# A change to a kernel

A Trainium2 kernel in raw Bass. Each change is traced through the code before it is run; then its result is given, and at the end why.

## The inputs

From the reference program:

~~~python
D_MODEL = 1024
BATCH = 1
SEQ = 1024
DEPTH = 1
DEC_BATCH = 8
DEC_SEQ = 8
PAST_LEN = 2048
PAGE_SIZE = 128
HEAD_DIM = 64
N_ATT_HEADS = 12
ATT_WIDTH = N_ATT_HEADS * HEAD_DIM
CONV_WIDTH = D_MODEL - ATT_WIDTH
MIX_WIDTH = ATT_WIDTH + CONV_WIDTH
CONV_K = 31
DILATED_BRANCHES = ((128, 1), (512, 4), (2048, 16))
MAX_WINDOW = 2048
N_BUCKETS = 32
MAX_EXACT = N_BUCKETS // 2
MAX_DISTANCE = 2048
N_MEM = 256
X_HEADS = 4
X_HEAD_DIM = D_MODEL // X_HEADS
D_FF = -(-(8 * D_MODEL) // (3 * 256)) * 256
EPS = 1e-6
ATT_SCALE = HEAD_DIM ** -0.5
X_SCALE = X_HEAD_DIM ** -0.5
kernel_name = 'hybrid_dilated_conformer_decoder_step'
_drawn_inputs = setup_inputs
def setup_inputs(seed: int = 0) -> dict:
    key = jax.random.key(seed)
    ks = jax.random.split(key, 32)
    f32 = jnp.float32
    buf_len = min(MAX_WINDOW, PAST_LEN)
    def nrm(k, shape, scale=1.0):
        return jax.random.normal(k, shape, f32) * scale
    def gain(k, shape):
        return 1.0 + 0.05 * jax.random.normal(k, shape, f32)
    return {
        'x_prompt': nrm(ks[0], (BATCH, SEQ, D_MODEL)),
        'x_sample': nrm(ks[1], (DEC_BATCH, DEC_SEQ, D_MODEL)),
        'mem_prompt': nrm(ks[2], (BATCH, N_MEM, D_MODEL)),
        'cache_win_k': nrm(ks[3], (DEPTH, DEC_BATCH, buf_len, N_ATT_HEADS, HEAD_DIM)),
        'cache_win_v': nrm(ks[4], (DEPTH, DEC_BATCH, buf_len, N_ATT_HEADS, HEAD_DIM)),
        'cache_conv': nrm(ks[5], (DEPTH, DEC_BATCH, CONV_K - 1, CONV_WIDTH), 0.5),
        'cache_mem_k': nrm(ks[6], (DEPTH, DEC_BATCH, N_MEM, X_HEADS, X_HEAD_DIM)),
        'cache_mem_v': nrm(ks[7], (DEPTH, DEC_BATCH, N_MEM, X_HEADS, X_HEAD_DIM)),
        'rpb_table': nrm(ks[8], (N_BUCKETS, N_ATT_HEADS), 0.5),
        'norm_mix_g': gain(ks[9], (DEPTH, D_MODEL)),
        'w_in': nrm(ks[10], (DEPTH, D_MODEL, 3 * ATT_WIDTH + 2 * CONV_WIDTH), D_MODEL ** -0.5),
        'conv_w': nrm(ks[11], (DEPTH, CONV_K, CONV_WIDTH), CONV_K ** -0.5),
        'conv_b': nrm(ks[12], (DEPTH, CONV_WIDTH), 0.02),
        'conv_ln_g': gain(ks[13], (DEPTH, CONV_WIDTH)),
        'conv_ln_b': nrm(ks[14], (DEPTH, CONV_WIDTH), 0.02),
        'w_out': nrm(ks[15], (DEPTH, MIX_WIDTH, D_MODEL), MIX_WIDTH ** -0.5),
        'norm_x_g': gain(ks[16], (DEPTH, D_MODEL)),
        'norm_mem_g': gain(ks[17], (DEPTH, D_MODEL)),
        'w_xq': nrm(ks[18], (DEPTH, D_MODEL, X_HEADS * X_HEAD_DIM), D_MODEL ** -0.5),
        'w_xk': nrm(ks[19], (DEPTH, D_MODEL, X_HEADS * X_HEAD_DIM), D_MODEL ** -0.5),
        'w_xv': nrm(ks[20], (DEPTH, D_MODEL, X_HEADS * X_HEAD_DIM), D_MODEL ** -0.5),
        'w_xo': nrm(ks[21], (DEPTH, X_HEADS * X_HEAD_DIM, D_MODEL), (X_HEADS * X_HEAD_DIM) ** -0.5),
        'norm_ffn_g': gain(ks[22], (DEPTH, D_MODEL)),
        'w_ffn_gate': nrm(ks[23], (DEPTH, D_MODEL, D_FF), D_MODEL ** -0.5),
        'w_ffn_up': nrm(ks[24], (DEPTH, D_MODEL, D_FF), D_MODEL ** -0.5),
        'w_ffn_down': nrm(ks[25], (DEPTH, D_FF, D_MODEL), D_FF ** -0.5),
        'norm_final_g': gain(ks[26], (D_MODEL,)),
    }
def setup_inputs(seed=0):
    import zlib
    import numpy as np
    out = dict(_drawn_inputs(seed))
    spreads = {}
    factors = {'conv_b': 4.631, 'conv_ln_g': 2.787, 'conv_ln_b': 8.0, 'norm_x_g': 8.0}
    for name, (base, spread) in spreads.items():
        noise = np.random.default_rng([zlib.crc32(name.encode()), seed]).standard_normal(out[name].shape)
        drawn = base * np.exp(spread * noise) if base else spread * noise
        out[name] = __import__('jax').numpy.asarray(drawn.astype(out[name].dtype))
    for name, factor in factors.items():
        out[name] = (out[name] * factor).astype(out[name].dtype)
    return out
~~~

## The kernel

This version passes the check below. Parts that the changes do not touch are left out, as marked.

~~~python
import math
from contextlib import ExitStack
import numpy as np
import concourse.bass as bass
from concourse import mybir
F32 = mybir.dt.float32
F32R = mybir.dt.float32r
ALU = mybir.AluOpType
ACT = mybir.ActivationFunctionType
AX = mybir.AxisListType
P = 128
D = 1024
KC = D // P
TP = 1024
NB, NI = 8, 8
TS = NB * NI
T = TP + TS
QT = TP // P
# ... lines 19 to 21 left out
HD, NH = 64, 12
AW = HD * NH
CW = D - AW
# ... lines 25 to 27 left out
NM = 256
XH, XD = 4, 256
# ... lines 30 to 38 left out
KT = FAR + NEAR
# ... lines 40 to 46 left out
    use = n // 2 + 1
# ... lines 48 to 50 left out
def layer_step(nc, A):
    ctx = ExitStack()
    with ctx:
        def sem(name):
            return ctx.enter_context(nc.semaphore(name))
        def sb(name, shape, dt=F32, where=ctx):
            return where.enter_context(nc.sbuf_tensor(name, shape, dt))
        bank = [ctx.enter_context(nc.psum_tensor(f"bank{i}", [P, 512], F32)) for i in range(8)]
        xT = sb("xT", [P, KC, T])
        def weight_slot(i, where=ctx):
# ... lines 61 to 63 left out
        ident = sb("ident", [P, P])
# ... lines 65 to 68 left out
        eps = sb("eps", [P, 1])
        s_new = ExitStack()
        q_blk = sb("q_blk", [P, PAIRS, NB, 32], where=s_new)
# ... lines 72 to 77 stand in the diff
        y_conv = xT[:, PAIRS:KC, :]
        s0 = ExitStack()
        x_work = sb("x_work", [P, 4, D], where=s0)
        g_mix = sb("g_mix", [P, D], where=s0)
# ... lines 82 to 138 left out
        s2.close()
        s_kv.close()
        halves = [d_strip[:, i * D:(i + 1) * D] for i in range(2)]
        for i in range(2):
            flat = kb[i][:, :, :, :].rearrange("p b t c -> p (b t c)")
            halves += [flat[:, 0:D], flat[:, D:2 * D]]
        x_again = halves + [strip[i][:, 0:D] for i in range(2)] + [kt2[:, :, :].rearrange("p g n -> p (g n)")]
# ... lines 146 to 151 stand in the diff
        s3m = ExitStack()
        mk_T = sb("mk_T", [P, KC, NM], where=s3m)
        mv_nat = sb("mv_nat", [P, 2, D], where=s3m)
        def norm_tools(where, tag):
            return dict(sq=[sb(f"sq{i}{tag}", [P, T], where=where) for i in range(2)],
                        acc=sb(f"acc{tag}", [P, T], where=where),
# ... lines 158 to 166 left out
        s3b = ExitStack()
        qx_s = sb("qx_s", [P, KC, TS], where=s3b)
        qx = sb("qx", [P, KC, TP], where=s3b)
        s3b.close()
        s3n = ExitStack()
        tools_x = norm_tools(s3n, "x")
        m_stat = sb("m_stat", [P, 6], where=s3n)
        m_ssq, m_rms, m_rinv = m_stat[:, 0:2], m_stat[:, 2:4], m_stat[:, 4:6]
# ... lines 175 to 194 stand in the diff
        act_hi = sb("act_hi", [P, 2, T], F32R, s4)
        act_lo = sb("act_lo", [P, 2, T], F32R, s4)
        gated = sb("gated", [P, 2, T], where=s4)
        f_th = sb("f_th", [P, T], where=s4)
        f_in = sb("f_in", [P, T], where=s4)
        factor = sb("factor", [P, T], where=s4)
        s4.close()
        s3.close()
# ... lines 203 to 205 left out
        N_OUT = FIRST_QKV + 3 * PAIRS
        M_TILES = [("O", 0), ("O", 1), ("O", 2), ("M", 0), ("O", 3), ("M", 1), ("O", 4), ("M", 2), ("O", 5), ("M", 3),
# ... lines 208 to 210 left out
        def m_place(kind, j):
            i = M_TILES.index((kind, j))
            return i % 3, i // 3 + 1 + (N_OUT // 2 if i % 3 < 2 else 0)
        def beside(j):
            return next(tile for tile in M_TILES[M_TILES.index(("M", j)) + 1:] if tile[0] != "M")
        def turned_beside(tile):
            return [j for j in range(2 * KC) if beside(j) == tile]
        N_XO = N_OUT + len(M_TILES) - len(M_TILES[2::3])
# ... lines 219 to 223 left out
        w_used = [sem(f"w_used{i}") for i in range(3)]
# ... lines 225 to 243 left out
        dve_step = sem("dve_step")
# ... lines 245 to 303 left out
        mk_out = sem("mk_out")
        xq_ready = sem("xq_ready")
        xq_done = sem("xq_done")
        xs_ready = sem("xs_ready")
        xmx_done = sem("xmx_done")
        xe_done = sem("xe_done")
        xn_done = sem("xn_done")
        xt_turned = sem("xt_turned")
        xt_done = sem("xt_done")
# ... lines 313 to 334 stand in the diff
        f_gated = sem("f_gated")
        f_silu = sem("f_silu")
        f_whole = sem("f_whole")
# ... lines 338 to 345 left out
        def proj_products(slot, rhs_hi, rhs_lo, groups, banks, chunks=KC):
# ... lines 347 to 413 left out
        VALUE_DMAS = 10
        def member(u, g):
            return 2 * (u // 4) + g // 2, 2 * (u % 4) + g % 2
# ... lines 417 to 422 stand in the diff
            def hold(s, value):
                sp_.wait_ge(s, value)
                sp_.sem_inc(tick, 1)
            def load_w(n, src):
                slot, use = weight_turn(n)
                if n >= 2:
                    sp_.wait_ge(w_ready[slot], use - 1)
                sp_.dma_start(w_raw[slot][:, :].rearrange("p (k c) -> p k c", c=P), src)\
                   .then_inc(w_loaded[slot], 16)
            def w_cols(w, c0):
                return w[:, c0:c0 + P].rearrange("(k p) c -> p k c", p=P)
            x_p, x_s = A["x_prompt"], A["x_sample"]
            def load_x(t):
                if t < QT:
                    sp_.dma_start(x_nat[t], x_p[t * P:(t + 1) * P, :]).then_inc(x_in[t], 16)
                else:
                    sp_.dma_start(x_nat[t][0:TS, :], x_s).then_inc(x_in[t], 16)
            load_x(0)
            sp_.dma_start(g_mix[:, :], A["norm_mix_g"].partition_broadcast(P)).then_inc(gmix_loaded, 16)
# ... lines 442 to 450 left out
            sp_.dma_start(vec_nat[0:TAPS, :], A["conv_w"]).then_inc(vec_loaded, 16)
            for r, name in ((32, "conv_b"), (33, "conv_ln_g"), (34, "conv_ln_b")):
                sp_.dma_start(vec_nat[r:r + 1, :], A[name]).then_inc(vec_loaded, 16)
            for r, name in ((0, "norm_x_g"), (8, "norm_ffn_g"), (16, "norm_final_g")):
                sp_.dma_start(gain_nat[r:r + KC, :], A[name]).then_inc(vec_loaded, 16)
# ... lines 456 to 547 left out
            def load_x_again(t):
                rows, src = (P, x_p[t * P:(t + 1) * P, :]) if t < QT else (TS, x_s)
                sp_.dma_start(x_again[t][0:rows, :], src).then_inc(x_loaded[t // 3], 16)
            def load_m(i):
                kind, j = M_TILES[i]
# ... lines 553 to 613 left out
            for t in range(2):
                sp_.dma_start(mn[t], A["mem_prompt"][t * P:(t + 1) * P, :]).then_inc(m_in, 16)
            sp_.wait_ge(sr_done, 3 * UNITS)
            sp_.dma_start(g_mem, A["norm_mem_g"].partition_broadcast(P)).then_inc(m_in, 16)
            for i in range(5, len(M_TILES)):
                load_m(i)
            def load_w_at(n, i, per, src):
                slot, use = weight_turn(n, i, per)
# ... lines 622 to 642 stand in the diff
                              .rearrange("(k p) c -> p k c", p=P))
            def load_gate_up(n, i, batch=None, of_values=0):
                for k, name in enumerate(("w_ffn_gate", "w_ffn_up") * 2):
                    if i is None:
                        load_w(n + k, w_cols(A[name], (k // 2) * P))
                    else:
                        load_w_at(n + k, i, 6, A[name][:, bass.ds((2 * i + (2 + k // 2)) * P, P)]
# ... lines 650 to 673 left out
            for t in range(QT + 1):
                sp_.wait_ge(y_done[0], t + 1)
                sp_.wait_ge(y_done[1], t + 1)
                rows, dst = (P, A["out_yp"][t * P:(t + 1) * P, :]) if t < QT else (TS, A["out_ys"])
                sp_.dma_start(dst, y_nat[t][0:rows, :]).then_inc(stored, 16)
            sp_.wait_ge(mk_out, 16)
# ... lines 680 to 683 left out
        def _(pool):
# ... lines 685 to 751 left out
        def _(pe):
            pe.wait_ge(pool_step, 5)
            def turn_x(t):
                rows = P if t < QT else TS
# ... lines 756 to 1072 left out
            def project_out(j):
                def free(g):
# ... lines 1075 to 1094 left out
            def project_q(j):
                def free(g):
# ... lines 1097 to 1100 left out
                    else:
                        pe.wait_ge(xq_done, 3 * (j - 2) + g + 1)
# ... lines 1103 to 1112 left out
            for kind, j in M_TILES:
                if kind == "O":
                    project_out(j)
                elif kind == "M":
                    project_memory(j)
# ... lines 1118 to 1124 stand in the diff
                    if v >= 2:
                        pe.wait_ge(xe_done, v - 1)
                    for c in range(2):
# ... lines 1128 to 1140 stand in the diff
                    u = v - 3
                    hf = u // 4
# ... lines 1143 to 1208 stand in the diff
            def gate_up(n, i=None):
                for k in range(4):
# ... lines 1211 to 1229 left out
                    last.then_inc(w_used[slot], 1)
# ... lines 1231 to 1269 left out
        def _(act):
            act.wait_ge(pool_step, 5)
            act.activation(first_root[:, :], eps[:, :], ACT.Sqrt)
            for t in range(QT + 1):
                rows, at = (P if t < QT else TS), slice(t, t + 1)
                act.wait_ge(x_in[t], 16)
                act.activation(squares_of_x[0:rows, :], x_nat[t][0:rows, :], ACT.Square,
                               accum_out=ssq[0:rows, at]).then_inc(x_rms, 1)
                act.wait_ge(x_rms, 2 * t + 1)
                act.activation(rms[0:rows, at], ssq[0:rows, at], ACT.Sqrt, bias=eps[0:rows, 0:1],
                               scale=1.0 / D).then_inc(x_rms, 1)
# ... lines 1281 to 1303 left out
            def read_kv(c, which, j):
# ... lines 1305 to 1312 left out
                full = min(t1, QT)
# ... lines 1314 to 1318 left out
            def swish_half(c):
                for g, (t0, n) in enumerate(GROUPS):
                    act.wait_ge(ln_step, 10 + 3 * c + g + 1)
                    act.activation(ln_sq[:, c, t0:t0 + n], y_conv[:, c, t0:t0 + n], ACT.Identity,
                                   bias=half_vec[:, c, 1:2], scale=half_vec[:, c, 0:1]).then_inc(ln_act, 1)
# ... lines 1324 to 1344 left out
            def turned_p(d):
                for i in range(5):
                    src, free = filled("P", d, i)
# ... lines 1348 to 1351 left out
            def softmax(d):
                for e in range(4):
                    h, s = e % 2, e // 2
                    act.wait_ge(nm_ready, 4 * d + e + 1)
                    act.activation(sp[:, h, segment(d, s)], sp[:, h, segment(d, s)], ACT.Exp, bias=nmax[:, h, s:s + 1],
                                   accum_out=rsum[:, h, s:s + 1]).then_inc(ex_done, 1)
# ... lines 1358 to 1361 left out
            def turned_sample_p(u):
                for i, (t0, t1) in enumerate(NEW_TILES):
                    src, free = filled("PS", u, i)
                    full = min(t1, KT)
# ... lines 1366 to 1418 left out
            def root(tools, turn):
                act.wait_ge(n_sum, turn + 1)
                for a, z, n in ((0, QT, P), (QT, QT + 1, TS)):
                    act.activation(tools["rms"][0:n, a:z], bank[7][0:n, a:z], ACT.Sqrt, bias=eps[0:n, 0:1],
                                   scale=1.0 / D).then_inc(n_rms, 1)
            def memory_hi(t):
                for j in range(2):
                    act.wait_ge(m_turned, 2 * t + j + 1)
                    act.activation(m_hi[:, 4 * j:4 * j + 4, t * P:(t + 1) * P],
                                   bank[6 + j][:, :].rearrange("p (k n) -> p k n", k=4), ACT.Copy).then_inc(m_hi_done, 1)
            def read_memory(j):
                slot, use = m_place("M", j)
                act.wait_ge(w_used[slot], use)
# ... lines 1432 to 1442 left out
            for g, (t0, n) in enumerate(GROUPS):
                act.wait_ge(r_added, 3 * KC + 3 + g + 1)
                for k in range(KC):
                    act.activation(g_hi[:, k, t0:t0 + n], xT[:, k, t0:t0 + n], ACT.Copy,
                                   scale=gains[:, k:k + 1]).then_inc(n_hi, 1)
            square(tools_x, 0, KC // 2 - 1, 1)
            for kind, j in M_TILES[M_TILES.index(("O", KC - 1)):]:
                if kind == "M":
# ... lines 1451 to 1513 stand in the diff
            square(tools_f, 1, KC // 2 - 1, 0)
            for g, (t0, n) in enumerate(GROUPS):
                act.wait_ge(r_added, 57 + g + 1)
                for k in range(KC):
                    act.activation(g_hi[:, k, t0:t0 + n], xT[:, k, t0:t0 + n], ACT.Copy,
                                   scale=gains[:, KC + k:KC + k + 1]).then_inc(fn_hi, 1)
# ... lines 1520 to 1530 left out
            def act_hi_parts(i=None):
                if i is not None:
                    act.wait_ge(d_added, 24 * i + 26)
                for ch in range(2):
                    act.wait_ge(f_whole, ch + 1 if i is None else 2 * i + (ch + 3))
                    act.activation(act_hi[:, ch, :], gated[:, ch, :], ACT.Copy).then_inc(f_hi, 1)
# ... lines 1537 to 1550 left out
            for t in range(QT + 1):
# ... lines 1552 to 1555 left out
                act.activation(y_nat[t][0:n, 0:512], (bank[0], bank[2])[t % 2][0:n, :], ACT.Copy,
                               scale=tools_f["rinv"][0:n, t:t + 1])\
                   .then_inc(y_done[0], 1)
        @block.vector
        def _(dve):
# ... lines 1561 to 1576 left out
            for t in range(QT + 1):
                rows, at = (P if t < QT else TS), slice(t, t + 1)
# ... lines 1579 to 1927 left out
            for j in range(KC - 1):
# ... lines 1929 to 1932 left out
                if j == 0:
                    dve.wait_ge(m_in, 48)
                    dve.wait_ge(m_step, 4)
                    dve.reciprocal(m_rinv, m_rms).then_inc(m_step, 1)
                    dve.wait_ge(m_step, 5)
                    for t in range(2):
                        dve.scalar_tensor_tensor(out=mn[t], in0=mn[t], scalar=m_rinv[:, t:t + 1], in1=g_mem,
                                                 op0=ALU.mult, op1=ALU.mult).then_inc(m_step, 1)
                add_square(tools_x, 0, j // 2, j % 2)
                if j == 1:
                    for t in range(2):
                        for i in range(2):
                            dve.wait_ge(m_hi_done, 2 * t + i + 1)
                            at = (slice(None), slice(4 * i, 4 * i + 4), slice(t * P, (t + 1) * P))
                            dve.tensor_tensor(m_lo[at], bank[6 + i][:, :].rearrange("p (k n) -> p k n", k=4),
                                              m_hi[at].bitcast(F32), ALU.subtract).then_inc(m_lo_done, 1)
            for m in turned_beside(("O", KC - 1)):
                read_mem(m)
            for g, (t0, n) in enumerate(GROUPS):
                add_out_group(KC - 1, g)
                for k in range(KC):
                    dve.wait_ge(n_hi, KC * g + k + 1)
                    dve.scalar_tensor_tensor(out=g_lo[:, k, t0:t0 + n], in0=xT[:, k, t0:t0 + n],
                                             scalar=gains[:, k:k + 1], in1=g_hi[:, k, t0:t0 + n].bitcast(F32),
                                             op0=ALU.mult, op1=ALU.subtract).then_inc(n_lo, 1)
# ... lines 1958 to 1966 left out
            read_q(0)
            for j in range(1, KC):
# ... lines 1969 to 1983 stand in the diff
                    dve.reciprocal(xrr[:, at], xrs[:, at]).then_inc(xn_done, 1)
# ... lines 1985 to 2038 stand in the diff
            add_square(tools_f, 1, KC // 2 - 1, 0)
            for g, (t0, n) in enumerate(GROUPS):
                add_group(N_XO, 1, KC // 2 - 1, 1, g)
                for k in range(KC):
                    dve.wait_ge(fn_hi, KC * g + k + 1)
                    dve.scalar_tensor_tensor(out=g_lo[:, k, t0:t0 + n], in0=xT[:, k, t0:t0 + n],
                                             scalar=gains[:, KC + k:KC + k + 1],
                                             in1=g_hi[:, k, t0:t0 + n].bitcast(F32), op0=ALU.mult, op1=ALU.subtract)\
# ... lines 2047 to 2054 left out
            def gate(n, i=None):
                base, first_ch = (0, 0) if i is None else (4, 2)
                at = lambda v, per: v if i is None else per * i + v
                for ch in range(2):
                    for k in range(2):
                        slot, use = weight_turn(n + 2 * ch + k, i, 6)
                        for g, (t0, w) in enumerate(GROUPS):
# ... lines 2062 to 2064 left out
                            else:
                                dve.wait_ge(w_used[slot], use)
                            if k == 0:
                                if ev > 3:
                                    dve.wait_ge(f_silu, at(ev - 3, 6))
                                dve.tensor_tensor(f_in[:, t0:t0 + w], bank[g][:, 0:w], factor[:, t0:t0 + w],
                                                  ALU.mult).then_inc(f_gate, 1)
                            else:
                                out = gated[:, ch, t0:t0 + w]
                                dve.wait_ge(f_silu, at(ev, 6))
                                dve.scalar_tensor_tensor(out=out, in0=out, scalar=0.5, in1=bank[3 + g][:, 0:w],
                                                         op0=ALU.mult, op1=ALU.mult).then_inc(f_gated, 1)
# ... lines 2077 to 2178 left out
~~~

## The check

Each version is built for the chip and then run in the instruction-level simulator with its race detector on. The run must end, and the outputs must be finite and agree with the reference within bounds. A version can fail by a data race, a semaphore race, a deadlock, NaN or inf, wrong values, a read of memory that it has not written, or a refusal by the build. The simulator fills memory that was never written with NaN and refuses most reads of bytes that still belong to an earlier tile.

## Change 1, to the kernel above

~~~diff
--- before.py
+++ after.py
@@ -72,6 +72,11 @@
         ks_nat = sb("ks_nat", [TS, AW], where=s_new)
         vs_nat = sb("vs_nat", [P, AW], where=s_new)
         s_new.close()
+        s_mem = ExitStack()
+        c_slots = [sb("c_slot0", [P, 8, NM], where=s_mem)]
+        cs = [sb(f"cs{i}", [P, NM], where=s_mem) for i in range(2)]
+        cp_T = [sb(f"cp_T{i}", [P, 2, P], where=s_mem) for i in range(2)]
+        s_mem.close()
         weight_slots.append(weight_slot(2))
         w_raw, w_hi, w_lo = zip(*weight_slots)
         q_T = [xT[:, c, 0:TP] for c in range(PAIRS)]
@@ -146,6 +151,12 @@
         kt_flat = kt01[:, :, :].rearrange("p g n -> p (g n)")
         mn = [kt_flat[:, 0:D], kt_flat[:, D:2 * D]]
         g_mem = d_row[:, 0:D]
+        s_last = ExitStack()
+        sb("over_hi", [P, 6, T], where=s_last)
+        c_slot3 = sb("c_slot3", [P, 8, NM], where=s_last)
+        sb("over_lo", [P, 8 * T - 8 * NM], where=s_last)
+        ckt = [sb(f"ckt{i}", [P, 512], where=s_last) for i in range(4)]
+        s_last.close()
         s3 = ExitStack()
         g_hi = sb("g_hi", [P, KC, T], F32R, s3)
         g_lo = sb("g_lo", [P, KC, T], F32R, s3)
@@ -175,20 +186,21 @@
         s3n.close()
         s3a.close()
         s3c = ExitStack()
+        c_slots += [sb(f"c_slot{i}", [P, 8, NM], where=s3c) for i in (1, 2)] + [c_slot3]
+        xp_T = [sb(f"xp_T{i}", [P, 2, 512], where=s3c) for i in range(2)]
+        sb("over_keys", [P, 2 * NM], where=s3c)
+        cq = sb("cq", [P, XH, 2, 4, 32], where=s3c)
+        sb("over_factor", [P, TS], where=s3c)
+        sb("over_queries", [P, KC, T], where=s3c)
         xp = [sb(f"xp{i}", [P, NM], where=s3c) for i in range(2)]
-        xp_T = [sb(f"xp_T{i}", [P, 2, 512], where=s3c) for i in range(2)]
         xmx = sb("xmx", [P, 2], where=s3c)
         xm = sb("xm", [P, 2], where=s3c)
         xrs = sb("xrs", [P, 2], where=s3c)
         xrr = sb("xrr", [P, 2], where=s3c)
-        ckt = [sb(f"ckt{i}", [P, 512], where=s3c) for i in range(2)]
-        cq_pad = [sb(f"cq_pad{i}", [P, 320], where=s3c) for i in range(2)]
-        cs = [sb(f"cs{i}", [P, NM], where=s3c) for i in range(2)]
-        cp_T = [sb(f"cp_T{i}", [P, 2, P], where=s3c) for i in range(2)]
-        c_out = [sb(f"c_out{i}", [P, D], where=s3c) for i in range(2)]
         c_stat = sb("c_stat", [P, 2, 4], where=s3c)
         s3c.close()
-        c_kv = [qx[:, 2 * i:2 * i + 2, :] for i in range(4)]
+        c_slots.append(qx[:, 0:2, :].rearrange("p a (n c) -> p (a n) c", c=NM))
+        c_out = [qx[:, 2, i * XD:(i + 1) * XD] for i in range(2)]
         s3m.close()
         s4 = ExitStack()
         tools_f = norm_tools(s4, "f")
@@ -313,22 +325,16 @@
         xv_ready = sem("xv_ready")
         xv_hi = sem("xv_hi")
         xv_lo = sem("xv_lo")
-        c_in = [sem(f"c_in{i}") for i in range(4)]
+        c_in = [sem(f"c_in{i}") for i in range(5)]
         cq_ready = sem("cq_ready")
-        ct_turned = [sem(f"ct_turned{i}") for i in range(2)]
-        ct_done = [sem(f"ct_done{i}") for i in range(2)]
+        xf_full = [sem(f"xf_full{i}") for i in range(2)]
+        xf_free = [sem(f"xf_free{i}") for i in range(2)]
         cs_ready = sem("cs_ready")
         c_act = sem("c_act")
         c_dve = sem("c_dve")
-        c_turned = sem("c_turned")
-        co_ready = sem("co_ready")
-        co_done = [sem(f"co_done{i}") for i in range(2)]
-        co_turned = sem("co_turned")
         co_hi = sem("co_hi")
-        co_lo = sem("co_lo")
-        def own_head(h):
-            return bank[h // 2][:, 256 * (h % 2):256 * (h % 2) + 256]\
-                .rearrange("p (c b r) -> p c b r", c=2, b=4)[:, :, :, NI * h:NI * h + NI]
+        def own_head(h, src):
+            return src[:, 0:2 * P].rearrange("p (c b r) -> p c b r", c=2, b=4)[:, :, :, NI * h:NI * h + NI]
         f_ready = sem("f_ready")
         f_tanh = sem("f_tanh")
         f_gate = sem("f_gate")
@@ -417,6 +423,29 @@
         def member_columns(g):
             return slice(P * (g // 2), P * (g // 2) + P)
         NEW_TILES = ((0, 4), (4, 8), (8, 11))
+        XU = XH * QT
+        def beside_step(v):
+            n, odd = divmod(v, 2)
+            parts = []
+            if not odd and 1 <= n <= 8:
+                parts.append(("S", n - 1, 0))
+            if not odd and n in (5, 9):
+                parts.append(("C", n // 9, 0))
+            if n < 8:
+                parts += [("K", n, 2 * odd), ("K", n, 2 * odd + 1)]
+            elif n < 16:
+                parts.append(("W" if odd else "V", n - 8, 0))
+            return parts
+        XFILL = {}
+        for v in range(XU):
+            for part in beside_step(v):
+                if part[0] != "S":
+                    XFILL[part] = len(XFILL)
+        def xfill(kind, n, i=0):
+            f = XFILL[kind, n, i]
+            return bank[5 + f % 2], f % 2, f // 2
+        def c_place(kind, n):
+            return (n % 4, n // 4 + 1) if kind == "K" else ((4, 0, 1, 2)[n % 4], n // 4 + (3 if n % 4 else 1))
         block = ctx.enter_context(nc.Block())
         @block.sync
         def _(sp_):
@@ -622,21 +651,42 @@
                 hold(w_ready[slot], use - 1)
                 sp_.dma_start(w_raw[slot][:, :].rearrange("p (k c) -> p k c", c=P), src)\
                    .then_inc(w_loaded[slot], 16)
+            def load_c(kind, n):
+                e, h = divmod(n, XH)
+                slot = c_place(kind, n)[0]
+                rows = A["cache_mem_k" if kind == "K" else "cache_mem_v"].rearrange("b t c -> (b t) c")
+                sp_.dma_start(c_slots[slot][:, :, :],
+                              rows[4 * e * NM:4 * (e + 1) * NM, h * XD:(h + 1) * XD].rearrange("(n p) c -> p n c", p=P))\
+                   .then_inc(c_in[slot], 16)
+            def tile_used(kind, j):
+                slot, use = m_place(kind, j)
+                sp_.wait_ge(w_used[slot], use)
+            def part_done(kind, n, i=0):
+                _, b, turn = xfill(kind, n, i)
+                sp_.wait_ge(xf_full[b], turn + 1)
+            load_w(N_XO, w_cols(A["w_xo"], 0))
+            tile_used("Q", 6)
+            load_c("K", 0)
+            tile_used("M", 15)
+            load_c("K", 1)
+            load_c("K", 2)
             sp_.wait_ge(m_kv_done, 2 * KC)
             sp_.dma_start(A["out_mk"].rearrange("(t p) c -> p t c", p=P), mk_nat[:, :, :]).then_inc(mk_out, 16)
+            tile_used("Q", 7)
+            load_c("K", 3)
+            load_w(N_XO + 1, w_cols(A["w_xo"], P))
             sp_.dma_start(A["out_mv"].rearrange("(t p) c -> p t c", p=P), mv_nat[:, :, :]).then_inc(stored, 16)
-            for c in range(2):
-                load_w(N_XO + c, w_cols(A["w_xo"], c * P))
-            for n in range(2 * NB):
-                name, b = (("cache_mem_k", n) if n < NB else ("cache_mem_v", n - NB))
-                if n < 4:
-                    sp_.wait_ge(xs_ready, QT * (n + 1))
-                elif n < NB + 4:
-                    sp_.wait_ge(ct_turned[1], 2 * (n - 3))
+            for n in range(4, 8):
+                part_done("K", n - 4, 3)
+                load_c("K", n)
+            for n in range(8):
+                if n == 0:
+                    sp_.wait_ge(xs_ready, QT)
+                elif n < 4:
+                    part_done("K", n + 3, 3)
                 else:
-                    sp_.wait_ge(co_ready, 2 * (n - NB - 3))
-                sp_.dma_start(c_kv[n % 4][:, :, :], A[name][b, :, :].rearrange("(t p) c -> p t c", p=P))\
-                   .then_inc(c_in[n % 4], 16)
+                    part_done("V", n - 4)
+                load_c("V", n)
             with sp_.Fori(1, KC // 2) as i:
                 for c in range(2):
                     load_w_at(N_XO + c, i, 2, A["w_xo"][:, bass.ds((2 * i + c) * P, P)]
@@ -1118,7 +1168,61 @@
                 else:
                     project_q(j)
             pe.wait_ge(xq_done, 3 * KC)
-            XU = XH * QT
+            def xbank(kind, n, i=0):
+                out, b, turn = xfill(kind, n, i)
+                if turn:
+                    pe.wait_ge(xf_free[b], turn)
+                return out, xf_full[b]
+            def xread(kind, n, i=0):
+                _, b, turn = xfill(kind, n, i)
+                pe.wait_ge(xf_free[b], turn + 1)
+            def c_arrived(kind, n):
+                slot, load = c_place(kind, n)
+                pe.wait_ge(c_in[slot], 16 * load)
+                return c_slots[slot]
+            def turn_c_keys(n, b4):
+                src = c_arrived("K", n)
+                out, full = xbank("K", n, b4)
+                for c in range(2):
+                    for m in range(2):
+                        last = pe.transpose(out[:, (2 * c + m) * P:(2 * c + m + 1) * P],
+                                            src[:, 2 * b4 + m, c * P:(c + 1) * P], ident[:, :])
+                last.then_inc(full, 1)
+            def c_scores(n):
+                h = n % XH
+                xread("K", n, 2)
+                xread("K", n, 3)
+                pe.wait_ge(cq_ready, n + 1)
+                if n == XH:
+                    pe.wait_ge(c_act, 1)
+                for c in range(2):
+                    for b4 in range(4):
+                        last = pe.matmul(bank[7][32 * b4:32 * b4 + 32, 0:NM], cq[:, h, c, b4, :],
+                                         ckt[b4][:, c * NM:(c + 1) * NM], start=h == 0 and c == 0,
+                                         stop=h == XH - 1 and c == 1)
+                last.then_inc(cs_ready, 1)
+            def turn_c_p(e):
+                pe.wait_ge(c_act, e + 1)
+                out, full = xbank("C", e)
+                for m in range(2):
+                    last = pe.transpose(out[:, m * P:(m + 1) * P], cs[e][:, m * P:(m + 1) * P], ident[:, :])
+                last.then_inc(full, 1)
+            def c_values(n):
+                e = n // XH
+                src = c_arrived("V", n)
+                xread("C", e)
+                out, full = xbank("V", n)
+                for m in range(2):
+                    for b4 in range(4):
+                        last = pe.matmul(out[32 * b4:32 * b4 + 32, 0:XD], cp_T[e][:, m, 32 * b4:32 * b4 + 32],
+                                         src[:, 2 * b4 + m, :], start=m == 0, stop=m == 1)
+                last.then_inc(full, 1)
+            def turn_c_out(n):
+                xread("V", n)
+                out, full = xbank("W", n)
+                for c in range(2):
+                    last = pe.transpose(out[:, c * P:(c + 1) * P], c_out[n % 2][:, c * P:(c + 1) * P], ident[:, :])
+                last.then_inc(full, 1)
             for v in range(XU + 3):
                 if v < XU:
                     h, qb = divmod(v, QT)
@@ -1128,13 +1232,24 @@
                         last = pe.matmul(bank[v % 2][:, 0:NM], qx[:, 2 * h + c, qb * P:(qb + 1) * P],
                                          mk_T[:, 2 * h + c, :], start=c == 0, stop=c == 1)
                     last.then_inc(xs_ready, 1)
+                    for kind, n, i in beside_step(v):
+                        if kind == "K":
+                            turn_c_keys(n, i)
+                        elif kind == "S":
+                            c_scores(n)
+                        elif kind == "C":
+                            turn_c_p(n)
+                        elif kind == "V":
+                            c_values(n)
+                        else:
+                            turn_c_out(n)
                 if 2 <= v < XU + 2:
                     u = v - 2
                     pe.wait_ge(xn_done, 2 * u + 2)
-                    if u >= 2:
-                        pe.wait_ge(xt_done, u - 1)
+                    if u:
+                        pe.wait_ge(xt_done, u)
                     for m in range(2):
-                        last = pe.transpose(bank[2 + u % 2][:, m * P:(m + 1) * P], xp[u % 2][:, m * P:(m + 1) * P],
+                        last = pe.transpose(bank[2][:, m * P:(m + 1) * P], xp[u % 2][:, m * P:(m + 1) * P],
                                             ident[:, :])
                     last.then_inc(xt_turned, 1)
                 if v >= 3 and (v - 3) % 4 == 3:
@@ -1143,66 +1258,16 @@
                     h = hf // 2
                     pe.wait_ge(xt_done, u + 1)
                     for c in range(2):
-                        if hf >= 2:
-                            pe.wait_ge(xv_lo, 2 * (hf - 2) + c + 1)
+                        if hf:
+                            pe.wait_ge(xv_lo, 2 * (hf - 1) + c + 1)
                         for m in range(2):
-                            last = pe.matmul(bank[4 + 2 * (hf % 2) + c][:, :],
+                            last = pe.matmul(bank[3 + c][:, :],
                                              mv_nat[:, m, h * XD + c * P:h * XD + (c + 1) * P],
                                              xp_T[hf % 2][:, m, :], start=m == 0, stop=m == 1)
                         last.then_inc(xv_ready, 1)
             pe.wait_ge(xv_lo, 16)
-            for q in range(XH * NB + 1):
-                if q < XH * NB:
-                    b, h = divmod(q, XH)
-                    if h == 0:
-                        pe.wait_ge(c_in[b % 4], 16 * (b // 4 + 1))
-                    if q >= 2:
-                        pe.wait_ge(ct_done[q % 2], q // 2)
-                    for c in range(2):
-                        for m in range(2):
-                            last = pe.transpose(bank[q % 2][:, (2 * c + m) * P:(2 * c + m + 1) * P],
-                                                c_kv[b % 4][:, m, (2 * h + c) * P:(2 * h + c + 1) * P], ident[:, :])
-                    last.then_inc(ct_turned[q % 2], 1)
-                if q >= 1:
-                    b, h = divmod(q - 1, XH)
-                    if h == 0:
-                        pe.wait_ge(cq_ready, b + 2)
-                    pe.wait_ge(ct_done[(q - 1) % 2], (q - 1) // 2 + 1)
-                    for c in range(2):
-                        last = pe.matmul(bank[4 + b // 4][32 * (b % 4):32 * (b % 4) + 32, 0:NM],
-                                         cq_pad[b % 2][:, 32 * (2 * h + c):32 * (2 * h + c) + 32],
-                                         ckt[(q - 1) % 2][:, c * NM:(c + 1) * NM], start=h == 0 and c == 0,
-                                         stop=h == XH - 1 and c == 1)
-                    if h == XH - 1:
-                        last.then_inc(cs_ready, 1)
-            for e in range(2):
-                pe.wait_ge(c_act, 2 * e + 1)
-                for m in range(2):
-                    last = pe.transpose(bank[2 + e][:, m * P:(m + 1) * P], cs[e][:, m * P:(m + 1) * P], ident[:, :])
-                last.then_inc(c_turned, 1)
-                pe.wait_ge(c_act, 2 * e + 2)
-                for b4 in range(4):
-                    b = 4 * e + b4
-                    pe.wait_ge(c_in[b % 4], 16 * (b // 4 + 3))
-                    for half in range(2):
-                        if e and b4 == 0:
-                            pe.wait_ge(co_done[half], 1)
-                        for m in range(2):
-                            last = pe.matmul(bank[6 + half][32 * b4:32 * b4 + 32, :],
-                                             cp_T[e][:, m, 32 * b4:32 * b4 + 32],
-                                             c_kv[b % 4][:, m, 512 * half:512 * half + 512],
-                                             start=m == 0, stop=m == 1)
-                        last.then_inc(co_ready, 1)
-            for e in range(2):
-                for half in range(2):
-                    pe.wait_ge(co_done[half], e + 1)
-                    if e:
-                        pe.wait_ge(co_lo, 2 * half + 2)
-                    for k in range(4):
-                        last = pe.transpose(bank[half][:, k * P:(k + 1) * P],
-                                            c_out[e][:, (4 * half + k) * P:(4 * half + k + 1) * P], ident[:, :])
-                    last.then_inc(co_turned, 1)
-            pe.wait_ge(co_lo, 8)
+            for n in range(6, 8):
+                xread("W", n)
             project_stream(N_XO, KC // 2, None, (g_hi, g_lo), residual_banks, GROUPS,
                            r_added, r_ready, 6, 30)
             ffn_prods = [[proj_products(s, g_hi, g_lo, GROUPS, bank[3 * s:3 * s + 3]) for s in range(2)]]
@@ -1451,63 +1516,63 @@
                     read_memory(j)
                 elif (kind, j) == ("Q", 0):
                     root(tools_x, 0)
-            for v in range(XH * QT + 4):
-                if v < XH * QT:
+            def xfilled(kind, n, i=0):
+                src, b, turn = xfill(kind, n, i)
+                act.wait_ge(xf_full[b], turn + 1)
+                return src, xf_free[b]
+            def read_c_keys(n, b4):
+                src, free = xfilled("K", n, b4)
+                if n:
+                    act.wait_ge(cs_ready, n)
+                act.activation(ckt[b4][:, :], src[:, :], ACT.Copy).then_inc(free, 1)
+            def c_exp(e):
+                act.wait_ge(c_dve, 3 * e + 2)
+                act.activation(cs[e][:, :], bank[7][:, 0:NM], ACT.Exp, bias=c_stat[:, e, 1:2],
+                               accum_out=c_stat[:, e, 2:3]).then_inc(c_act, 1)
+            def read_c_p(e):
+                src, free = xfilled("C", e)
+                act.activation(cp_T[e][:, :, :], src[:, 0:NM].rearrange("p (m n) -> p m n", m=2), ACT.Copy)\
+                   .then_inc(free, 1)
+            def c_out_hi(n):
+                e, h = divmod(n, XH)
+                src, _ = xfilled("W", n)
+                act.activation(g_hi[:, 2 * h:2 * h + 2, TP + 32 * e:TP + 32 * e + 32]
+                               .rearrange("p c (b i) -> p c b i", b=4), own_head(h, src), ACT.Copy).then_inc(co_hi, 1)
+            slot, use = m_place("Q", KC - 1)
+            act.wait_ge(w_used[slot], use)
+            act.wait_ge(mk_out, 16)
+            for v in range(XU + 4):
+                if v < XU:
                     act.wait_ge(xmx_done, 2 * v + 2)
                     if v >= 2:
                         act.wait_ge(xt_turned, v - 1)
                         act.wait_ge(xn_done, 2 * (v - 1))
                     act.activation(xp[v % 2][:, :], bank[v % 2][:, 0:NM], ACT.Exp, bias=xmx[:, v % 2:v % 2 + 1],
                                    accum_out=xrs[:, v % 2:v % 2 + 1]).then_inc(xe_done, 1)
-                if 2 <= v < XH * QT + 2:
+                    for kind, n, i in beside_step(v):
+                        if kind == "K" and i % 2 == 0:
+                            read_c_keys(n, i)
+                        elif kind == "S" and n % XH == XH - 1:
+                            c_exp(n // XH)
+                        elif kind == "C":
+                            read_c_p(n)
+                        elif kind == "W":
+                            c_out_hi(n)
+                if 2 <= v < XU + 2:
                     u = v - 2
                     hf = u // 4
                     act.wait_ge(xt_turned, u + 1)
                     if hf >= 2 and u % 4 == 0:
                         act.wait_ge(xv_ready, 2 * (hf - 1))
                     act.activation(xp_T[hf % 2][:, :, (u % 4) * P:(u % 4 + 1) * P],
-                                   bank[2 + u % 2][:, 0:NM].rearrange("p (m n) -> p m n", m=2), ACT.Copy)\
+                                   bank[2][:, 0:NM].rearrange("p (m n) -> p m n", m=2), ACT.Copy)\
                        .then_inc(xt_done, 1)
                 if v >= 4 and (v - 4) % 4 == 3:
                     hf = (v - 4) // 4
                     for c in range(2):
                         act.wait_ge(xv_ready, 2 * hf + c + 1)
                         act.activation(g_hi[:, 2 * (hf // 2) + c, 512 * (hf % 2):512 * (hf % 2) + 512],
-                                       bank[4 + 2 * (hf % 2) + c][:, :], ACT.Copy).then_inc(xv_hi, 1)
-            act.wait_ge(xv_lo, 16)
-            act.wait_ge(mk_out, 16)
-            def keys_of(b):
-                for h in (0, 2):
-                    act.wait_ge(ct_turned[0], 2 * b + h // 2 + 1)
-                    act.activation(ckt[0][:, :], bank[0][:, :], ACT.Copy).then_inc(ct_done[0], 1)
-            def exp_of(e):
-                act.wait_ge(c_dve, 2 * e + 2)
-                act.activation(cs[e][:, :], bank[4 + e][:, 0:NM], ACT.Exp, bias=c_stat[:, e, 1:2],
-                               accum_out=c_stat[:, e, 2:3]).then_inc(c_act, 1)
-            def turned_of(e):
-                act.wait_ge(c_turned, e + 1)
-                act.activation(cp_T[e][:, :, :], bank[2 + e][:, 0:NM].rearrange("p (m n) -> p m n", m=2), ACT.Copy)\
-                   .then_inc(c_act, 1)
-            for b in range(4):
-                keys_of(b)
-            keys_of(4)
-            exp_of(0)
-            for b in range(5, NB):
-                keys_of(b)
-            turned_of(0)
-            exp_of(1)
-            for e in range(2):
-                act.wait_ge(c_dve, 5 + e)
-                act.wait_ge(co_ready, 8 * e + 7)
-                act.activation(c_out[e][:, 0:512], bank[6][:, :], ACT.Copy, scale=c_stat[:, e, 3:4])\
-                   .then_inc(co_done[0], 1)
-                if e == 0:
-                    turned_of(1)
-            for e in range(2):
-                for h in range(XH):
-                    act.wait_ge(co_turned, 2 * e + h // 2 + 1)
-                    act.activation(g_hi[:, 2 * h:2 * h + 2, TP + 32 * e:TP + 32 * e + 32]
-                                   .rearrange("p c (b i) -> p c b i", b=4), own_head(h), ACT.Copy).then_inc(co_hi, 1)
+                                       bank[3 + c][:, :], ACT.Copy).then_inc(xv_hi, 1)
             with act.Fori(0, KC // 2 - 1) as i:
                 for s in range(2):
                     square(tools_f, 1, i, s)
@@ -1969,15 +2034,54 @@
                 for m in turned_beside(("Q", j)):
                     read_mem(m)
                 read_q(j)
-            for v in range(XH * QT + 5):
-                if v < XH * QT:
+            def fill_queries(e, h):
+                dve.tensor_copy(cq[:, h, :, :, NI * h:NI * h + NI],
+                                qx_s[:, 2 * h:2 * h + 2, 4 * NI * e:4 * NI * (e + 1)]
+                                .rearrange("p c (b i) -> p c b i", b=4)).then_inc(cq_ready, 1)
+            def xfilled(kind, n, i=0):
+                src, b, turn = xfill(kind, n, i)
+                dve.wait_ge(xf_full[b], turn + 1)
+                return src, xf_free[b]
+            def read_c_keys(n, b4):
+                src, free = xfilled("K", n, b4)
+                if n:
+                    dve.wait_ge(cs_ready, n)
+                dve.tensor_copy(ckt[b4][:, :], src[:, :]).then_inc(free, 1)
+            def c_max(e):
+                dve.wait_ge(cs_ready, XH * (e + 1))
+                dve.tensor_reduce(c_stat[:, e, 0:1], bank[7][:, 0:NM], AX.X, ALU.max).then_inc(c_dve, 1)
+                dve.wait_ge(c_dve, 3 * e + 1)
+                dve.tensor_scalar(c_stat[:, e, 1:2], c_stat[:, e, 0:1], -1.0, None, ALU.mult).then_inc(c_dve, 1)
+            def c_inverse(e):
+                dve.wait_ge(c_act, e + 1)
+                dve.reciprocal(c_stat[:, e, 3:4], c_stat[:, e, 2:3]).then_inc(c_dve, 1)
+            def read_c_values(n):
+                e = n // XH
+                src, free = xfilled("V", n)
+                dve.wait_ge(c_dve, 3 * e + 3)
+                dve.tensor_scalar(c_out[n % 2], src[:, 0:XD], c_stat[:, e, 3:4], None, ALU.mult).then_inc(free, 1)
+            def c_out_lo(n):
+                e, h = divmod(n, XH)
+                src, free = xfilled("W", n)
+                dve.wait_ge(co_hi, n + 1)
+                at = (slice(None), slice(2 * h, 2 * h + 2), slice(TP + 32 * e, TP + 32 * e + 32))
+                dve.tensor_tensor(g_lo[at].rearrange("p c (b i) -> p c b i", b=4), own_head(h, src),
+                                  g_hi[at].rearrange("p c (b i) -> p c b i", b=4).bitcast(F32), ALU.subtract)\
+                   .then_inc(free, 1)
+            dve.wait_ge(xq_done, 3 * KC)
+            dve.memset(cq[:, :, :, :, :], 0.0).then_inc(dve_step, 1)
+            dve.wait_ge(dve_step, 10)
+            for h in range(XH):
+                fill_queries(0, h)
+            for v in range(XU + 5):
+                if v < XU:
                     dve.wait_ge(xs_ready, v + 1)
                     dve.tensor_reduce(xm[:, v % 2:v % 2 + 1], bank[v % 2][:, 0:NM], AX.X, ALU.max)\
                        .then_inc(xmx_done, 1)
                     dve.wait_ge(xmx_done, 2 * v + 1)
                     dve.tensor_scalar(xmx[:, v % 2:v % 2 + 1], xm[:, v % 2:v % 2 + 1], -1.0, None, ALU.mult)\
                        .then_inc(xmx_done, 1)
-                if 1 <= v < XH * QT + 1:
+                if 1 <= v < XU + 1:
                     u = v - 1
                     at = slice(u % 2, u % 2 + 1)
                     dve.wait_ge(xe_done, u + 1)
@@ -1985,54 +2089,27 @@
                     dve.wait_ge(xn_done, 2 * u + 1)
                     dve.tensor_scalar(xp[u % 2][:, :], xp[u % 2][:, :], xrr[:, at], None, ALU.mult)\
                        .then_inc(xn_done, 1)
+                for kind, n, i in beside_step(v):
+                    if kind == "K" and i % 2:
+                        read_c_keys(n, i)
+                    elif kind == "S" and n % XH == XH - 1:
+                        c_max(n // XH)
+                    elif kind == "C":
+                        c_inverse(n)
+                    elif kind == "V":
+                        read_c_values(n)
+                    elif kind == "W":
+                        c_out_lo(n)
+                    if kind == "S" and n < XH:
+                        dve.wait_ge(cs_ready, n + 1)
+                        fill_queries(1, n)
                 if v >= 5 and (v - 5) % 4 == 3:
                     hf = (v - 5) // 4
                     for c in range(2):
                         dve.wait_ge(xv_hi, 2 * hf + c + 1)
                         at = (slice(None), 2 * (hf // 2) + c, slice(512 * (hf % 2), 512 * (hf % 2) + 512))
-                        dve.tensor_tensor(g_lo[at], bank[4 + 2 * (hf % 2) + c][:, :], g_hi[at].bitcast(F32),
+                        dve.tensor_tensor(g_lo[at], bank[3 + c][:, :], g_hi[at].bitcast(F32),
                                           ALU.subtract).then_inc(xv_lo, 1)
-            def pad_queries(b):
-                if b >= 2:
-                    dve.wait_ge(cs_ready, b - 1)
-                for c in range(2):
-                    last = dve.tensor_copy(cq_pad[b % 2][:, 32 * c:32 * c + 288].rearrange("p (h r) -> p h r", h=XH)
-                                           [:, :, 0:NI],
-                                           qx_s[:, :, b * NI:(b + 1) * NI].rearrange("p (h c) i -> p h c i", c=2)
-                                           [:, :, c, :])
-                last.then_inc(cq_ready, 1)
-            dve.wait_ge(mk_out, 16)
-            for p in range(2):
-                last = dve.memset(cq_pad[p][:, :], 0.0)
-            last.then_inc(cq_ready, 1)
-            dve.wait_ge(cq_ready, 1)
-            pad_queries(0)
-            for b in range(NB):
-                if b < NB - 1:
-                    pad_queries(b + 1)
-                for h in (1, 3):
-                    dve.wait_ge(ct_turned[1], 2 * b + h // 2 + 1)
-                    dve.tensor_copy(ckt[1][:, :], bank[1][:, :]).then_inc(ct_done[1], 1)
-                if b % 4 == 3:
-                    e = b // 4
-                    dve.wait_ge(cs_ready, b + 1)
-                    dve.tensor_reduce(c_stat[:, e, 0:1], bank[4 + e][:, 0:NM], AX.X, ALU.max).then_inc(c_dve, 1)
-                    dve.wait_ge(c_dve, 2 * e + 1)
-                    dve.tensor_scalar(c_stat[:, e, 1:2], c_stat[:, e, 0:1], -1.0, None, ALU.mult).then_inc(c_dve, 1)
-            for e in range(2):
-                dve.wait_ge(c_act, 2 * e + 1)
-                dve.reciprocal(c_stat[:, e, 3:4], c_stat[:, e, 2:3]).then_inc(c_dve, 1)
-                dve.wait_ge(c_dve, 5 + e)
-                dve.wait_ge(co_ready, 8 * e + 8)
-                dve.tensor_scalar(c_out[e][:, 512:D], bank[7][:, :], c_stat[:, e, 3:4], None, ALU.mult)\
-                   .then_inc(co_done[1], 1)
-            for e in range(2):
-                for h in range(XH):
-                    dve.wait_ge(co_hi, 4 * e + 2 * (h // 2) + 2)
-                    at = (slice(None), slice(2 * h, 2 * h + 2), slice(TP + 32 * e, TP + 32 * e + 32))
-                    dve.tensor_tensor(g_lo[at].rearrange("p c (b i) -> p c b i", b=4), own_head(h),
-                                      g_hi[at].rearrange("p c (b i) -> p c b i", b=4).bitcast(F32), ALU.subtract)\
-                       .then_inc(co_lo, 1)
             add_residual(N_XO, tools_f, 1, KC // 2 - 1)
             for g in range(3):
                 add_group(N_XO, 1, KC // 2 - 1, 0, g)
~~~

### Trace

1. The hunks in order.
- Hunk 1: `s_mem` overlay (`c_slot0`, `cs`, `cp_T`) at the place of weight slot 2.
- Hunk 2: `s_last` overlay (`c_slot3`, four `ckt`) over `g_hi`/`g_lo`.
- Hunk 3: new `s3c` layout, with `c_slot1`, `c_slot2`, `xp_T`, `cq`, and `xp` past the queries. `c_slots[4]` and `c_out` lie on `qx`.
- Hunk 4: semaphores `xf_full`, `xf_free`, five `c_in`; `own_head` takes a source.
- Hunk 5: the schedule `beside_step`, `xfill` (banks 5, 6), `c_place`.
- Hunk 6: `sync` loads by head and half batch.
- Hunks 7 to 9: PE does the cache work inside the prompt loop; bank 2 for turned p, banks 3 and 4 for values, bank 7 for cache scores.
- Hunks 10 to 12: the ACT and DVE counterparts.

2. Overlay of hunk 1. `c_slot0` takes 8192 B, `cs` 2048 and `cp_T` 2048, 12288 in all. A weight slot of raw, hi and lo at 4096 each gives the same. Is the slot free? `len(M_TILES[2::3])` gives slot 2 its own tiles, and `weight_turn` afterwards uses two slots. `sync` loads K0 after `tile_used("Q", 6)`. The middle of `M_TILES` is left out; with 32 tiles, index 29 is the last for slot 2, which fits Q6. ACT writes `cs` and `cp_T` after `w_used` of Q7, later in PE order. Nothing printed contradicts this.

3. Overlay of hunk 2. `over_hi` ends at float 6T, so `c_slot3` covers 6T to 6T+2048, inside `g_hi` chunks 6 and 7 (2176 floats). `over_lo` ends at 14T, so `ckt` covers `g_lo` chunks 6 and 7. Can these be read by Q7 still? `load_c("K", 3)` follows `tile_used("Q", 7)`. ACT waits `w_used[slot]` for Q7 and DVE waits `xq_done` 24. When are the chunks rewritten? `c_out_hi(3)` is at v=23 and the prompt's head 3 at v=31. The last K7 turn is at v=15 and the last scores at v=16, where DVE's `c_max(1)` waits `cs_ready` 8. V loads use slots 4, 0, 1, 2, never 3. Closed.

4. Overlay of hunk 3. `over_queries` is KC*T floats, the size of `qx_s` plus `qx`. `cq` (4096 B) plus `over_factor` (256) equals one [P, T] tile. `xp_T` is first written after `act.wait_ge(mk_out, 16)`, which fits `mk_nat`. DVE clears `cq` only after `xq_done` 24. The `s3a` allocations are left out, so the exact match is not provable here.

5. Space. Printed sizes: `xT` 34816, three weight slots 36864, `g_hi`/`g_lo` 69632, `mk_T`/`mv_nat` 16384, `s3c` through `over_queries` 16384+8192+2048+4096+256+34816 = 65792, then `xp` 2048 and about 160 of small tiles. With `ident` this is about 226200 of 229376 active bytes. The Trainium skill's SBUF page reserves 16 KiB for DMA descriptors, leaving about 208 KiB. The old kernel already held `qx` together with the memory tiles and seems to exceed that: 34816+36864+69632+16384 plus `m_hi`, `m_lo`, `mk_nat` (24576) plus queries 34816 is 217088. So that reserve does not seem to bind, if `s3a` is as guessed. The new `s3c` layout adds about 2.2 KB past the queries. Left-out lines decide the rest; some risk of a refusal remains.

6. The schedule. K0 to K4 take fills 0 to 19. At v=10 C0 takes 20 (bank 5); K5 to K7 take 21 to 32; V0 33, W0 34, C1 35, V1 36, W1 37, up to V7 48 and W7 49. Can ACT and DVE both increment one `xf_free` out of turn? PE fills turn t only after `xf_free[b]` reaches t, and its reader waits `xf_full` t+1, so increments are serial. For W only DVE frees, after `co_hi`, so ACT and DVE do not collide in the bank.

7. First trip. PE v=0 fills banks 5 and 6 with K0 parts 0 and 1; v=1 fills parts 2 and 3 after one free each. v=2 runs `c_scores(0)`: `xread` of parts 2 and 3 covers 0 and 1, being earlier turns of the same two banks. `cq_ready` 1 comes from `fill_queries(0, 0)`. Then K1,0 is filled, and ACT waits `cs_ready` 1 before overwriting `ckt[0]`, which PE has issued earlier in v=2. No cycle.

8. Does the memset reach the fill safely? `dve.wait_ge(dve_step, 10)` separates them; the earlier increments are left out. `fill_queries(1, n)` waits `cs_ready` n+1, so scores(n) have read half 0, and scores(4) wait `cq_ready` 5, met at v=2.

9. Bank 7. Each quadrant starts at h==0, c==0 and accumulates through h=3. By the Trainium skill's PSUM page the clear covers bank × quadrants written, so the four 32-row groups are independent. `c_max(0)` waits `cs_ready` 4, `c_exp(0)` waits `c_dve` 2, and scores(4) wait `c_act` 1. `c_dve` runs 1, 2, 3 for e=0 and 4, 5, 6 for e=1; the second exp waits 5 and the values wait 6.

10. Middle trip v=10. PE: S4, C0 (bank 5, after K4,2 is freed), K5,0 (bank 6, after K4,3), K5,1 (bank 5, after ACT reads C0). ACT order is C, K5,0; DVE order is inverse, K5,1. Closed.

11. Loads. Slot 0 holds K0, K4, V1, V5: `c_place` gives loads 1, 2, 3, 4. V1 waits `part_done("K", 4, 3)`, V5 waits V1. Slot 4 holds V0 and V4; V0 waits `xs_ready` 8, so head 0's queries are read. `c_out` lies in `qx` chunk 2, read for head 1 through v=15; DVE writes it at v=16 after `xs_ready` 17. `c_out[0]` again at v=20 follows W0's `xf_full`, taken at v=17.

12. Values. Source rows 2*b4+m match (b t) cut into 128. Each score quadrant holds rows 8h+i; V(n) multiplies all rows by head h and `own_head` takes rows 8h. Output columns TP+32e+8b+i match.

13. Prompt part. One bank 2: PE waits `xt_done` u, done by ACT in its step v-1. ACT's exp at v waits `xt_turned` v-1, issued by PE in its step v-1. Banks 3 and 4: PE at v=4hf+6 waits `xv_lo` from DVE at 4hf+4. Last trips are PE v=34 and DVE v=36; `beside_step` is empty for v≥32. No deadlock.

14. The exit. PE waits `xv_lo` 16 and W6, W7. `project_stream` then reads complete `g_hi` and `g_lo`; `co_hi` carries ACT's writes through DVE. `load_w(N_XO)` and `load_w(N_XO + 1)` keep their order. `out_mv` comes later than before, with the number of `stored` increments unchanged; who waits before `tools_f` is left out.

15. Forecast: a pass. The riskiest new accesses are the `ckt` writes over `g_lo`, closed by `xq_done` 24 on DVE and `w_used` of Q7 on ACT. What remains is the hidden layout: space first, then an overlay that differs from the guess.

Verdict before the run: it passes the check (chance of passing: 79 in 100).

### Result

The version deadlocked.

~~~text
DeadlockException: Deadlock detected!
simulate(): machine quiescent with 13 timeline(s) still parked — deadlock:
  Core 0: PE waits for ACT, ACT waits for PE.
  The program has branches, so an instruction said to be still to come may never run.
  Core 0: PE is stuck at I-8822 (Matmult, kernel.py:1188): xf_free0 (Sem225) is 10 and must be >= 11. ACT I-11626 (Activation, kernel.py:1534) would add 1, but comes 2 instructions after I-11623, where ACT is stuck; 14 more instructions would add to it.
  Core 0: ACT is stuck at I-11623 (EventSemaphore, just before kernel.py:1550): xt_turned (Sem212) is 8 and must be >= 9. PE I-8829 (Matmult, kernel.py:1252) would add 1, but comes 6 instructions after I-8822, where PE is stuck; 23 more instructions would add to it.
  Core 0: PL is stuck at I-1428 (RegisterAlu, just before kernel.py:748): w_loaded0 (Sem100) is 368 and must be >= 384. SP I-707 (DMACopy, kernel.py:652) would add 16, but comes 11 instructions after I-681, where SP is stuck; 12 more instructions would add to it.
  Core 0: DVE is stuck at I-14380 (EventSemaphore, just before kernel.py:2049): xf_full0 (Sem223) is 11 and must be >= 12. PE I-8825 (Matmult, kernel.py:1188) would add
~~~

## Trying a fix

PE lacks `xf_free0` 11 and ACT lacks `xt_turned` 9; the DVE line, which is cut, lacks `xf_full0` 12. Step v=10 has three fills: C0 is 20, K5,0 is 21, K5,1 is 22. Fill 22 needs C0's bank freed by ACT. ACT reads C0 only after its step-10 wait for `xt_turned` 9, which PE supplies with the transposes of u=8, placed behind `beside_step` in the same step. The added loop ahead of those transposes sets off the circle. A repair must raise `xt_turned` before any same-step fill waits for ACT. Moving C0 within v=10 only exchanges the blocked fill, and every step from 11 to 15 holds two K fills too. Moving PE's loop behind the transposes covers every step; v=18 has only two fills.

~~~diff
--- before.py
+++ after.py
@@ -1233,15 +1233,4 @@
                                          mk_T[:, 2 * h + c, :], start=c == 0, stop=c == 1)
                     last.then_inc(xs_ready, 1)
-                    for kind, n, i in beside_step(v):
-                        if kind == "K":
-                            turn_c_keys(n, i)
-                        elif kind == "S":
-                            c_scores(n)
-                        elif kind == "C":
-                            turn_c_p(n)
-                        elif kind == "V":
-                            c_values(n)
-                        else:
-                            turn_c_out(n)
                 if 2 <= v < XU + 2:
                     u = v - 2
@@ -1253,4 +1242,15 @@
                                             ident[:, :])
                     last.then_inc(xt_turned, 1)
+                for kind, n, i in beside_step(v):
+                    if kind == "K":
+                        turn_c_keys(n, i)
+                    elif kind == "S":
+                        c_scores(n)
+                    elif kind == "C":
+                        turn_c_p(n)
+                    elif kind == "V":
+                        c_values(n)
+                    else:
+                        turn_c_out(n)
                 if v >= 3 and (v - 3) % 4 == 3:
                     u = v - 3
~~~

The moved transposes wait only for `xn_done` and `xt_done` from step v-1 of DVE and ACT, so ACT passes to C0 and frees the bank for fill 22. Fill numbers, loads and space stay the same, and the loop is empty from v=32. V and W fills still depend on earlier steps' reads. The main risk is a fault after v=10 that the deadlock hid, likely in the left-out overlays or in the later `out_mv` store. Chance of passing: 83 in 100.

The patched version passed the check.

The run bears out that the transposes ahead of the beside work remove the circle, and shows no second fault; the patched version was not run on a chip. This is a cure that keeps the whole change. Only the order on PE is given up: the cache work of a step now starts behind its transposes. "A repair must raise `xt_turned`" is too strong: `read_c_p` ahead of ACT's `xt_turned` wait would also break the circle, untried.

## Why change 1 failed

The rule is that an engine stopped at a wait does not reach the increments behind it in its queue, so a cycle of such waits across queues never ends. Before the change, PE came to the cache work only after `pe.wait_ge(xv_lo, 16)`, with the prompt loop finished, so no cache wait could stand in front of a prompt transpose.

A chip would hang too: the Trainium skill's page on debugging hangs names an unsatisfiable set of semaphore waits as a cause.

The trace in hindsight. Step 13 went wrong: "ACT's exp at v waits `xt_turned` v-1, issued by PE in its step v-1." PE has `u = v - 2` in step v, so the increment to v-1 comes in PE's step v, in the failing version behind that step's beside work.

Step 10 reached the deciding place, "K5,1 (bank 5, after ACT reads C0)", and closed it from the order inside the beside parts alone. It left out the exp's waits, which stand before `read_c_p` on ACT.

The other step with a C part, v=18, has no such cycle. It fills 35 (bank 6) and 36 (bank 5), and `c_values(1)` has `e = n // XH` = 0, so it calls `xread("C", 0)`, freed in v=10. C1 is first read back by `c_values(4)` at v=24.

The fill numbers of step 6 are right. Step 5's doubt about space did not come true, since the version was built and simulated, and the patched version passed.

To carry over. When side work is put into a software-pipelined loop on several engines, take each step in which one engine waits for another's work of the same step, and write out both engines' waits in issue order, with the main loop's own waits included and each increment placed in the step that gives it. Try first the steps that fill one bank twice or read their own fill back.
